# A change to a kernel

A Trainium2 kernel in Tile. Each change is traced through the code before it is run; then its result is given, and at the end why.

## The inputs

From the reference program:

~~~python
D_MODEL = 1024
BATCH = 1
SEQ = 1024
DEPTH = 2
N_A_LAYERS = DEPTH // 2
N_B_LAYERS = DEPTH - N_A_LAYERS
RET_HEADS = 4
RET_QK_DIM = 256
RET_V_DIM = 512
RET_WIDTH = RET_HEADS * RET_V_DIM
RET_QK_WIDTH = RET_HEADS * RET_QK_DIM
RET_CHUNK = 128
ROPE_BASE = 10000.0
SB_HEADS = 8
SB_QK_DIM = 128
SB_V_DIM = 256
SB_QK_WIDTH = SB_HEADS * SB_QK_DIM
SB_WIDTH = SB_HEADS * SB_V_DIM
SB_BLOCK = 128
EPS = 1e-6
kernel_name = "yoco_retention_stickbreaking_hybrid"
_drawn_inputs = setup_inputs
def setup_inputs(seed: int = 0) -> dict:
    key = jax.random.key(seed)
    ks = jax.random.split(key, 12)
    d = D_MODEL
    ret_in_cols = 2 * RET_QK_WIDTH + 2 * RET_WIDTH
    sb_in_cols = SB_QK_WIDTH + SB_WIDTH
    kv_cols = SB_QK_WIDTH + SB_WIDTH
    def gain(k, shape):
        return 1.0 + 0.02 * jax.random.normal(k, shape, jnp.float32)
    def dense(k, shape, fan_in):
        return jax.random.normal(k, shape, jnp.float32) * (fan_in ** -0.5)
    return {
        "x": jax.random.normal(ks[0], (BATCH, SEQ, d), jnp.float32),
        "ret_norm_pre": gain(ks[1], (N_A_LAYERS, d)),
        "ret_w_in": dense(ks[2], (N_A_LAYERS, d, ret_in_cols), d),
        "ret_w_out": dense(ks[3], (N_A_LAYERS, RET_WIDTH, d), RET_WIDTH),
        "ret_norm_post": gain(ks[4], (N_A_LAYERS, d)),
        "kv_norm": gain(ks[5], (d,)),
        "w_kv": dense(ks[6], (d, kv_cols), d),
        "sb_norm_pre": gain(ks[7], (N_B_LAYERS, d)),
        "sb_w_in": dense(ks[8], (N_B_LAYERS, d, sb_in_cols), d),
        "sb_w_out": dense(ks[9], (N_B_LAYERS, SB_WIDTH, d), SB_WIDTH),
        "sb_norm_post": gain(ks[10], (N_B_LAYERS, d)),
    }
def setup_inputs(seed=0):
    import zlib
    import numpy as np
    out = dict(_drawn_inputs(seed))
    spreads = {}
    factors = {'ret_norm_post': 3.309, 'kv_norm': 4.223, 'sb_norm_pre': 4.375, 'sb_norm_post': 5.052}
    for name, (base, spread) in spreads.items():
        noise = np.random.default_rng([zlib.crc32(name.encode()), seed]).standard_normal(out[name].shape)
        drawn = base * np.exp(spread * noise) if base else spread * noise
        out[name] = __import__('jax').numpy.asarray(drawn.astype(out[name].dtype))
    for name, factor in factors.items():
        out[name] = (out[name] * factor).astype(out[name].dtype)
    return out
~~~

## The kernel

This version passes the check below. Parts that the changes do not touch are left out, as marked.

~~~python
import math
from contextlib import ExitStack
import numpy as np
import concourse.bass as bass
import concourse.tile as tile
from concourse import mybir
from concourse._compat import with_exitstack
F32 = mybir.dt.float32
F32R = mybir.dt.float32r
AF = mybir.ActivationFunctionType
ALU = mybir.AluOpType
D = 1024
SEQ = 1024
HT = 512
NH = 4
QK = 256
VD = 512
NPAIR = 4
# ... lines 19 to 21 left out
LEAD = 2
QSCALE = 1.0 / math.sqrt(128.0)
G_PRE, G_POST, G_KV, G_SB, G_SBPOST = range(5)
# ... lines 25 to 37 left out
    def __init__(self, pool, shape, dt, name, tag=None, bufs=None, psum=False, dram=False):
        self.pool, self.shape, self.dt, self.name, self.tag, self.bufs = pool, list(shape), dt, name, tag, bufs
        self.psum, self.dram = psum, dram
        self.real, self.log, self.users, self.left = None, [], 0, 0
        self.at = None
        n = math.prod(self.shape[1:])
        self.grain = 64 if n > 64 else 1
        self.view = View(self, (), np.arange(n, dtype=np.int32).reshape([1] + self.shape[1:]))
    def ap(self):
        if self.real is None:
            kw = dict(tag=self.tag, bufs=self.bufs) if self.bufs else {}
            self.real = self.pool.tile(self.shape, self.dt, name=self.name, **kw)
        return self.real
class View:
    def __init__(self, tile, chain, cells):
        self.tile, self.chain, self.cells = tile, chain, cells
# ... lines 54 to 89 left out
    def ap(self):
        x = self.tile.ap()
        for name, a, kw in self.chain:
            x = x[a[0]] if name == "__getitem__" else getattr(x, name)(*a, **kw)
        return x
# ... lines 95 to 112 left out
    def __init__(self, nc):
        self.nc, self.ops, self.last_weights, self.placed = nc, [], None, set()
        for e, name in enumerate(ENGINES):
            setattr(self, name, Engine(self, e, name))
    def tile(self, pool, shape, dt, name, tag=None, **kw):
        t = Tile(pool, shape, dt, name, tag=tag, **kw)
        if tag is None or tag not in self.placed:
            self.placed.add(tag)
            t.ap()
        return t.view
    def add(self, engine, method, args, kw):
        o = Op()
        o.i, o.engine, o.method, o.args, o.kw = len(self.ops), engine, method, args, kw
# ... lines 126 to 150 left out
        small = sum(1 for x in ins[1:] if x.size() <= 4 < n)
# ... lines 152 to 197 left out
    def __init__(self, rec, e, name):
        self._rec, self._e, self._name = rec, e, name
    def __getattr__(self, method):
        return lambda *a, **kw: self._rec.add(self._e, method, a, kw)
def in_turn_of_buffers(ops):
# ... lines 203 to 206 left out
    live, placed, put, waiting = {}, [None] * len(ops), [], []
# ... lines 208 to 237 left out
class Plan:
# ... lines 239 to 255 left out
        for seq in self.turn.values():
# ... lines 257 to 263 left out
        late = [0.0] * len(self.ops)
# ... lines 265 to 273 left out
    def run(self, late, look=True):
# ... lines 275 to 286 left out
        ahead = {tag: list(seq) for tag, seq in self.turn.items()}
        left = {t: len(u) for t, u in self.users.items()}
        last = dict.fromkeys(self.users, 0.0)
# ... lines 290 to 293 left out
        order = []
# ... lines 295 to 387 left out
    def best(self, rounds=3):
# ... lines 389 to 395 left out
        for _ in range(rounds):
            late = self.limits(when, t + 9000.0)
            order, start, end = self.run(late)
# ... lines 399 to 406 left out
def trunk(ctx, tc, xT, wts, gains, trig, ident_in, cols, grow_in, out):
    nc = rec = Recorder(tc.nc)
    sb = ctx.enter_context(tc.tile_pool(name="sb", bufs=1))
    ps = ctx.enter_context(tc.tile_pool(name="ps", bufs=1, space=bass.MemoryType.PSUM))
    dr = ctx.enter_context(tc.tile_pool(name="dr", bufs=1, space=bass.MemoryType.DRAM))
    BUFS = dict(b=28, f=25, w=7, small=24, col=8, ma=2, mb=2, z=2, o=2)
    GROUP = dict(xh="b", v="b", A="b", AT="b", S="b", ko="b", sgn="b", sc0="b", sc1="b", sc2="f", sc3="f", raw="b", wraw="f", f2="f",
                 sg="f", vo="f", tab="f", acc="f", qk="w", oT="w", whl="w", op="w", on="w")
    cnt = [0]
    def S(tag, shape, dt=F32):
        cnt[0] += 1
        group = GROUP.get(tag, tag)
        return rec.tile(sb, [128] + list(shape), dt, f"{tag}{cnt[0]}", tag=group, bufs=BUFS[group])
    def PS(tag):
        cnt[0] += 1
        return rec.tile(ps, [128, 512], F32, f"p{tag}{cnt[0]}", tag=tag, bufs=BUFS[tag], psum=True)
    def DRAM(name, dt):
        return rec.tile(dr, [128, 1024], dt, name, dram=True)
# ... lines 425 to 428 left out
    def dma(dst, src, eng=nc.sync):
        eng.dma_start(dst.bitcast(F32), src.bitcast(F32))
    V, A_, G, MM = nc.vector, nc.scalar, nc.gpsimd, nc.tensor.matmul
# ... lines 432 to 441 left out
    onesr = rec.tile(sb, [128, 128], F32R, "onesr")
    ones = rec.tile(sb, [128, 128], F32, "ones")
    V.memset(ones[:], 1.0)
    V.tensor_copy(onesr[:], ones[:])
    rouse = PS("z")
    for _ in range(8):
        MM(rouse[:].rearrange("p (a b) -> p a b", a=4), onesr[:], onesr[:].unsqueeze(1).broadcast_to([128, 4, 128]), start=True, stop=True)
    banks4 = ("ma", "ma", "mb", "mb")
    def late_constants():
        dma(ident[:], ident_in)
        dma(cc[:], cols)
        V.tensor_scalar(ncc[:], cc[:, 0:16], -1.0, None, ALU.mult)
# ... lines 454 to 468 stand in the diff
        MM(p, lh, rl, start=False, stop=False, **kw)
        MM(p, ll, rh, start=False, stop=stop, **kw)
    class Chunks(list):
        def __init__(self, chunks, pre=None):
            super().__init__(chunks)
            self.pre = pre
        def __getitem__(self, i):
            x = super().__getitem__(i)
            return Chunks(x, None if i.start else self.pre) if isinstance(i, slice) else x
        def __add__(self, other):
            turn = self[-2]
            def both():
                other.pre()
                turn()
            return Chunks(list(self)[:-2] + [both, self[-1]] + list(other), self.pre)
    def ahead(n, make):
        box = {}
        def get(u):
            if u < n and u not in box:
# ... lines 488 to 603 stand in the diff
            if nxt and nxt.pre and i == len(main) - 2:
                nxt.pre()
            m()
            for k, (steps, lead, tail) in enumerate(sides):
                n = len(main) - lead - tail
                upto = min(len(steps), len(steps) * max(0, i + 1 - lead) // n)
                while done[k] < upto:
                    steps[done[k]]()
                    done[k] += 1
    def sumsq(acc, src, c, eng):
        if not acc:
            acc.append(S("acc", [512]))
            A_.activation(acc[0][:], src, AF.Square)
        else:
            t = S("f2", [512])
            A_.activation(t[:], src, AF.Square)
            eng.tensor_tensor(acc[0][:], acc[0][:], t[:], ALU.add)
    def rstd_col(acc):
        p = PS("z")
        for b in range(4):
            MM(p[:, b:b + 1], acc[:, 128 * b:128 * b + 128], ones[:, 0:1], start=True, stop=True)
        ms = S("small", [4])
        V.tensor_scalar(ms[:], p[:, 0:4], 1.0 / D, EPS, ALU.mult, ALU.add)
        col = S("col", [4])
        G.tensor_tensor(col[:], ms[:], mhalf[:, 0:4], ALU.pow)
        return col
    def diag(col):
        d = hl("sgn")
        for b in range(4):
            n = slice(128 * b, 128 * b + 128)
            V.tensor_scalar(d[:, 0, n], ident[:], col[:, b:b + 1], None, ALU.mult)
            V.scalar_tensor_tensor(d[:, 1, n], ident[:], col[:, b:b + 1], f32(d[:, 0, n]), ALU.mult, ALU.subtract)
        return d
# ... lines 637 to 649 left out
    def keep_row(d):
        p = PS("z")
        for l in range(2):
            MM(p[:], onesr[:], d[:, l, :], start=l == 0, stop=l == 1)
        row = S("acc", [512])
        A_.activation(row[:], p[:], AF.Copy)
        return row
    def split(dst, src, scale=None):
        if scale is None:
            A_.activation(dst[0], src, AF.Copy)
            V.tensor_tensor(dst[1], src, f32(dst[0]), ALU.subtract)
        else:
            A_.activation(dst[0], src, AF.Copy, scale=scale)
            V.scalar_tensor_tensor(dst[1], src, scale, f32(dst[0]), ALU.mult, ALU.subtract)
# ... lines 664 to 670 stand in the diff
    aqk_d = [[[rec.tile(dr, [128, 512], F32, f"aqk{t}{h}{n}", dram=True) for n in range(4)] for h in range(NH)] for t in range(2)]
# ... lines 672 to 677 stand in the diff
    def a_prep():
        X = Ctx()
        X.op = {n: [None] * 4 for n in range(1, 8)}
        X.u = {7: [None] * 4, 2: [None] * 4}
        X.raw = [[None] * 4, [None] * 4]
        X.acc, X.col, X.d, X.row = [None, None], [None, None], [None, None], [None, None]
        X.cos, X.sin, X.big = [None, None], [None, None], {}
        def tables():
            for t in range(2):
                X.cos[t], X.sin[t] = S("tab", [512]), S("tab", [512])
                dma(X.cos[t][:], trig[0, :, HT * t:HT * t + HT])
                dma(X.sin[t][:], trig[1, :, HT * t:HT * t + HT])
        def hi_lo(x, src, scale=None):
# ... lines 691 to 695 left out
        def load(t, i, parts=(1, 0)):
            if X.raw[t][i] is None:
                X.raw[t][i] = S("S", [2, 512])
            raw = X.raw[t][i]
            for c in parts:
                k = 128 * (i + 4 * c)
                for o, w in ((0, 128), (128, 384)) if t and i == 0 and c else ((0, 512),):
                    dma(raw[:, c, o:o + w], xT[k:k + 128, HT * t + o:HT * t + o + w])
# ... lines 704 to 729 left out
        def col(t):
# ... lines 731 to 733 left out
        def row(t):
            X.row[t] = keep_row(X.d[t])
# ... lines 736 to 768 left out
        X.load, X.unnormed, X.squares, X.tables = load, unnormed, squares, tables
        X.stat = [[lambda f=f, t=t: f(t) for f in (col, dia, row)] for t in range(2)]
        X.late = [lambda f=f, i=i: f(i) for f in (op56, op34, op27) for i in range(4)]
        X.op1 = [lambda i=i: op1(i) for i in range(4)]
        return X
    def rope(x1, x2, cos, sin):
        t1, t2, t3, t4 = [S("f2", [512]) for _ in range(4)]
# ... lines 776 to 782 left out
    class AHead:
        def __init__(self, t, h):
            self.t, self.h = t, h
# ... lines 786 to 803 left out
        def scores(self):
# ... lines 805 to 816 left out
            def score(jb):
# ... lines 818 to 824 left out
                G.affine_select(s[:, :, 0:128], f32(s[:, :, 0:128]), [[0, 2], [1, 128]], ALU.is_ge, 0.0,
                                base=0, channel_multiplier=-1)
# ... lines 827 to 830 left out
        def mix(self):
# ... lines 832 to 857 left out
            def o(ib):
# ... lines 859 to 863 left out
                blocks = range(ib + 1) if self.t or ib < 3 else (3,)
# ... lines 865 to 883 left out
            late = []
# ... lines 885 to 891 left out
            def first():
# ... lines 893 to 901 left out
        def gate(self):
            box = {}
            def step(ib):
# ... lines 905 to 907 left out
                V.tensor_tensor(on, on, self.sg[ib][:], ALU.mult)
                pt = PS("z")
                il = slice(128 * ib, 128 * ib + 128)
                for e in range(4):
                    nc.tensor.transpose(pt[:, 128 * e:128 * e + 128], on[:, 128 * e:128 * e + 128], ident[:])
                A_.activation(o[:, :, il], pt[:].rearrange("p (e n) -> p e n", e=4), AF.Copy)
                if ib == 3:
# ... lines 915 to 923 stand in the diff
        def pieces(self, x):
            return x[:, 0, :], x[:, 1, :]
        def weights(self, n, i):
            def load(j, half):
                raw = S("raw", [1024])
                dma(raw[:], wts[self.base + 8 * j + 4 * half + i])
                return raw
            def plus(a, b):
                V.tensor_tensor(a[:], a[:], b[:], ALU.add)
                return a
            w = S("whl", [2, 1024], F32R)
            if n in (1, 2, 4):
                a = load(*{1: (0, 0), 2: (0, 1), 4: (1, 1)}[n])
            elif n == 7:
                a = plus(load(1, 0), load(0, 0))
            elif n == 6:
                a = self.s[i]
            elif n == 5:
                a = self.s[i] = plus(load(1, 0), load(1, 1))
            else:
                a = plus(self.s[i], load(0, 0))
                a = plus(load(0, 1), a)
            split(self.pieces(w), a[:])
            return w
# ... lines 948 to 954 stand in the diff
                a = load(*{1: (1, 0), 2: (1, 1), 3: (0, 1)}[n])
            elif n in (5, 7):
                a, b = (load(1, 0), load(0, 0)) if n == 5 else (load(0, 1), load(0, 0))
                V.tensor_tensor(a[:], a[:], b[:], ALU.subtract)
                if n == 5:
                    self.x[i] = a
            else:
                a, b = self.x[i], load(0, 1) if n == 6 else load(1, 1)
# ... lines 963 to 970 stand in the diff
                k[n, b] = S("f2", [512])
                A_.activation(k[n, b][:], p[:], AF.Copy)
            elif n == 6:
                u, y = S("f2", [512]), self.y(0, 0, b)
                V.tensor_tensor(u[:], p[:], k[1, b][:], ALU.add)
                V.tensor_tensor(y, u[:], k[3, b][:], ALU.add)
                k[6, b] = u
                self.put(0, 0, b, y)
            elif n == 7:
                u, y = k[6, b], self.y(0, 1, b)
                V.tensor_tensor(u[:], p[:], u[:], ALU.add)
                V.scalar_tensor_tensor(y, u[:], -1.0, k[5, b][:], ALU.mult, ALU.subtract)
                self.put(0, 1, b, y)
            elif n == 4:
                y = self.y(1, 1, b)
                V.scalar_tensor_tensor(y, p[:], -1.0, k[6, b][:], ALU.mult, ALU.subtract)
                self.put(1, 1, b, y)
            else:
# ... lines 989 to 998 stand in the diff
                self.get(at)
                self.get(at + 1)
                if i == 0 and n != 3:
                    self.banks[n] = [PS(tag) for tag in banks4]
            w, x = self.get(at)
            banks = self.banks[5 if n == 3 else n]
# ... lines 1005 to 1011 stand in the diff
        def chunks(self, *which):
            first = self.units.index((which[0], 0))
            return Chunks([lambda n=n, i=i, kk=kk: self.chunk(n, i, kk) for n in which for i in range(4) for kk in range(2)],
                          lambda: self.get(first))
    def a_post(t, acc, hold):
        box = {}
        def stat1():
            box["col"] = rstd_col(acc[0])
        def stat2():
            box["d"] = short_row(box["col"]) if t else diag(box["col"])
        def row():
            box["rows"] = psum_row(box["d"]) if t else keep_row(box["d"])
            box["acc"] = S("acc", [512])
        def load(k):
            y, raw = box[k] = hold[k % 4][:, k // 4], S("tab", [512])
            dma(raw[:], xT[128 * k:128 * k + 128, HT * t:HT * t + HT])
        def add(k):
            c2, c = divmod(k, 2)
            y, raw = box[k]
            V.scalar_tensor_tensor(y[:], y[:], gcol(G_POST, k), box["rows"][:], ALU.mult, ALU.mult)
            V.tensor_tensor(y[:], y[:], raw[:], ALU.add)
            dma(h_d[t][c2][:, 512 * c:512 * c + 512], y[:])
# ... lines 1034 to 1039 left out
                V.tensor_tensor(box["acc"][:], box["acc"][:], raw[:], ALU.add)
# ... lines 1041 to 1043 left out
    def in_turn(n, lead, load, add, square=None):
# ... lines 1045 to 1056 left out
    def pair(k):
        if k % 3 == 2:
            return S("tab", [512]), S("tab", [512])
        x = S("S", [2, 512])
        return x[:, 0], x[:, 1]
    def c_stats(t):
        box = {}
        def dia():
            box["d"] = short_row(colh[t]) if t else diag(colh[t])
        def row():
            rowh[t] = psum_row(box["d"]) if t else keep_row(box["d"])
        return [dia, row]
    def h_rows(t, i, hold):
        raw = hold[t][i]
        V.tensor_tensor(raw[:], raw[:], rowh[t][:].unsqueeze(1).broadcast_to([128, 2, 512]), ALU.mult)
        return raw
    def c_prep(hold):
        X = Ctx()
        X.op = {n: [None] * 4 for n in range(1, 8)}
        X.raw = [None] * 4
        X.big = {}
# ... lines 1078 to 1086 left out
        def early(i, c):
# ... lines 1088 to 1090 left out
        def rows(i):
            a, b = X.raw[i], h_rows(1, i, hold)
            t6 = S("f2", [512])
            V.tensor_tensor(a[:, 0], a[:, 0], b[:, 0], ALU.subtract)
            V.scalar_tensor_tensor(t6[:], a[:, 0], -1.0, b[:, 1], ALU.mult, ALU.subtract)
            V.scalar_tensor_tensor(a[:, 1], t6[:], -1.0, a[:, 1], ALU.mult, ALU.subtract)
            hi_lo(6, i, t6[:])
            X.raw[i] = a, b
# ... lines 1099 to 1108 left out
        return X, [lambda i=i: early(i, 1) for i in range(4)], [lambda i=i: early(i, 0) for i in range(4)], \
            [lambda f=f, i=i: f(i) for f in (rows, fives, sevens, rest) for i in range(4)]
    class Group:
        def __init__(self, base, kind, gain, X, banks, order, early=(), keep=True, alone=False):
# ... lines 1113 to 1127 left out
        def left(self, n, i):
# ... lines 1129 to 1134 left out
            def load(j, half, kt):
                raw = S("wraw", [512])
                dma(raw[:], wts[self.base + 4 * j + 2 * half + kt // 2, :, 512 * (kt % 2):512 * (kt % 2) + 512])
                return raw[:]
# ... lines 1139 to 1180 left out
        def put(self, t, j, b, src, sign):
            kind = self.kind
            if self.turned:
                t = 1 - t
            scale = None if sign > 0 else -1.0
# ... lines 1186 to 1192 left out
            elif kind in "KQ":
                h = 4 * j + b
                if kind == "Q":
                    scale = QSCALE * sign
# ... lines 1197 to 1211 left out
        def chunks(self, *which):
            kept, early = self.kept, self.early
# ... lines 1214 to 1220 left out
            def scaled(n, b, x, res=None):
                c = kept[n, b]
                res = res or c
                if self.raw:
                    col = self.X.col[0 if n == 7 else 1][:, b:b + 1]
# ... lines 1226 to 1233 left out
            def done(n, b, p):
# ... lines 1235 to 1267 left out
            def chunk(n, i, kk):
                at = self.units.index((n, i))
# ... lines 1270 to 1280 left out
                banks = self.banks[self.onto.get(n, n)]
                fresh = n in self.starts
                x = (self.X.u if self.raw and n in early else self.X.op)[n][kt]
                if self.base == 0 and n == 2 and kt < 2:
                    cl = slice(512 * kk, 512 * kk + 512)
# ... lines 1286 to 1289 left out
                for b in range(4):
                    p = banks[b]
                    if self.kind[0] in "Vvg":
                        bl, cl = slice(128 * b, 128 * b + 128), slice(512 * kk, 512 * kk + 512)
                        mm3(p[:], x[:, 0, bl], x[:, 1, bl], w[:, 0, cl], w[:, 1, cl], fresh and kt == 0, kt == 3, goes_on=not fresh)
                    else:
                        cl = slice(512 * kk + 128 * b, 512 * kk + 128 * b + 128)
                        mm3(p[:], w[:, 0, cl], w[:, 1, cl], x[:, 0, :], x[:, 1, :], fresh and kt == 0, kt == 3, goes_on=not fresh)
                if kt == 3:
                    for b in range(4):
                        done(n, b, banks[b])
            first, last = self.units.index((which[0], 0)), self.units.index((which[-1], 1))
            return Chunks([lambda n=n, i=i, kk=kk: chunk(n, i, kk) for n in which for i in range(2) for kk in range(2)],
# ... lines 1303 to 1316 stand in the diff
                dma(flat(x), kq_d[self.t][self.pr][n][:])
            if self.t:
                self.ko = hl("ko")
                dma(flat(self.ko), kq_d[0][self.pr][hh][:])
            if hh == 0:
                self.v = []
                for b in range(4):
                    x = S("v", [2, 2, 256], F32R)
                    dma(x[:].rearrange("p h l e -> p (h l e)"), v_d[self.t][self.pr][b][:])
                    self.v.append(x)
        def rows(self, hh):
            box = {}
            def row(tb, part):
# ... lines 1330 to 1332 left out
                K, Q, off = self.kq[hh], self.kq[2 + hh], self.off
# ... lines 1334 to 1353 left out
        def mix(self, hh):
            blocks = ([(0, s) for s in range(4)] if self.t else []) + [(1, s) for s in range(4)]
            nb = len(blocks)
            at, vv = [None] * nb, [None] * nb
            box = {}
            def turn(i):
# ... lines 1360 to 1372 left out
                tl = slice(128 * t0, 512)
                split((at[i][:, 0, tl], at[i][:, 1, tl]), p[:, tl])
            def mul(i):
                own, s = blocks[i]
                tl = slice(128 * s if own else 0, 512)
                if i == 0:
                    box["po"] = [PS("o"), PS("o")]
                    box["g"] = []
                    for e in range(2):
                        g = S("sg", [512])
                        dma(g[:], g_d[self.t][self.pr][2 * hh + e][:])
                        box["g"].append(g)
                vh, vl = vv[i]
                for e in range(2):
                    el = slice(128 * e, 128 * e + 128)
                    mm3(box["po"][e][:, tl], vh[:, el], vl[:, el], at[i][:, 0, tl], at[i][:, 1, tl], i == 0, i == nb - 1)
            def step(i):
                if i < nb:
                    turn(i)
# ... lines 1392 to 1430 stand in the diff
            if tb == 0:
# ... lines 1432 to 1481 stand in the diff
        def go(main, sides=None):
            if pend:
                m, s = pend.pop()
                merge(m, *(s() if s else []), nxt=main)
# ... lines 1486 to 1499 stand in the diff
            def sides():
                x = [(U[k].mix() + U[k].give + U[k].gate(), 0, 0)]
                if k < 7:
                    x.append((U[k + 1].scores(), 0, 0))
                return x
            return sides
        main = groups[0].chunks(2)
        X.load(1, 0, (1,))
        X.unnormed(1, 0)
        main.pre()
# ... lines 1510 to 1522 left out
        go(groups[4].chunks(7), lambda: [(X.late[:4], 0, 0)])
        for at, group in enumerate(groups):
            if at == 0:
                go(group.chunks(*order[0]), lambda: [(X.late[4:], 0, 4)])
            elif at == 5:
                go(group.chunks(1, 2))
                go(group.chunks(6), lambda: [(U[0].scores(), 0, 0)])
                for k, n in enumerate((7, 4, 5, 3)):
                    go(group.chunks(n), unit(k))
            else:
                if at == 2:
# ... lines 1534 to 1540 stand in the diff
        X, load, plain, late = c_prep(hold)
        post0, post1 = a_post(0, acc[0], hold[0]), []
        go(Y.chunks(4), lambda: [(post0[:9], 0, 0)])
# ... lines 1544 to 1592 stand in the diff
        rec.emit(order)
def _shape_constants():
    half = QK // 2
    inv = (np.float32(1.0) / (np.float32(10000.0) ** (np.arange(half, dtype=np.float32) / np.float32(half)))).astype(np.float32)
    ang = (np.arange(SEQ, dtype=np.float32)[None, :] * inv[:, None]).astype(np.float32)
    trig = np.stack([np.cos(ang.astype(np.float64)), np.sin(ang.astype(np.float64))]).astype(np.float32)
    cols = np.zeros((128, 32), np.float64)
    p = np.arange(128, dtype=np.float64)
    for h in range(NH):
        for b in range(4):
            lg = math.log1p(-(2.0 ** (-5.0 - h)))
            t = 128 * b + p
            cols[:, 4 * h + b] = np.exp(-lg * t)
            cols[:, 16 + 4 * h + b] = EPS * 256.0 * np.exp(-2.0 * lg * t)
# ... lines 1607 to 1616 stand in the diff
    from concourse.bass_utils import run_bass_kernel_spmd
    x = np.asarray(x)
    wi, wo = np.asarray(ret_w_in)[0], np.asarray(ret_w_out)[0]
    wk, si, so = np.asarray(w_kv), np.asarray(sb_w_in)[0], np.asarray(sb_w_out)[0]
# ... lines 1621 to 1635 stand in the diff
    ins = {
        "xT": np.ascontiguousarray(x[0].T),
        "wts": np.ascontiguousarray(np.concatenate(units)),
        "gains": np.ascontiguousarray(gains.transpose(2, 0, 1).reshape(128, 40)),
        "trig": trig,
        "ident": ident,
        "cols": cols,
        "grow": np.ascontiguousarray(np.broadcast_to(np.asarray(sb_norm_post).reshape(1, D), (128, D))),
    }
    nc = bacc.Bacc("TRN2", target_bir_lowering=False, num_devices=1, dynamic_dma_scratch_size=1024)
    arrays, args = {}, []
# ... lines 1647 to 1655 stand in the diff
~~~

## The check

Each version is built for the chip and then run in the instruction-level simulator with its race detector on. The run must end, and the outputs must be finite and agree with the reference within bounds. A version can fail by a data race, a semaphore race, a deadlock, NaN or inf, wrong values, a read of memory that it has not written, or a refusal by the build. The simulator fills memory that was never written with NaN and refuses most reads of bytes that still belong to an earlier tile. Tile gives a tile its slot at its first write; tiles of one tag take their slots in the order in which the code first writes them, while other ready work may be reordered; a deadlock over slots is found when the kernel is built.

## Change 1, to the kernel above

~~~diff
--- before.py
+++ after.py
@@ -454,15 +454,6 @@
         V.tensor_copy(identr[:], ident[:])
     def gcol(which, c):
         return gn[:, which * 8 + c:which * 8 + c + 1]
-    def unit(idx, gain=None):
-        w = S("whl", [2, 1024], F32R)
-        for c in range(2):
-            o = 512 * c
-            raw = S("wraw", [512])
-            dma(raw[:], wts[idx, :, o:o + 512])
-            for a, b, g in [(p[0] - o, p[1] - o, p[2]) for p in gain if o <= p[0] < o + 512] if gain else [(0, 512, None)]:
-                split((w[:, 0, o + a:o + b], w[:, 1, o + a:o + b]), raw[:, a:b], g)
-        return w
     def mm3(p, lh, ll, rh, rl, start, stop, goes_on=False):
         kw = dict(skip_group_check=True) if goes_on else {}
         MM(p, lh, rh, start=start, stop=False, **kw)
@@ -488,116 +479,6 @@
                 box[u] = make(u)
             return box.get(u)
         return get
-    def proj(base, xh, typ, evac, gain=None):
-        box = {}
-        get = ahead(4, lambda kk: unit(base + kk, gain(kk) if gain else None))
-        def chunk(j):
-            kk, half, c = j // 4, j // 2 % 2, j % 2
-            i = 2 * kk + c
-            if j == 0:
-                box["b"] = [PS(n) for n in banks4]
-            w, x, banks = get(kk), xh[i], box["b"]
-            if j % 4 == LEAD:
-                get(kk + 1)
-            for b in (2 * half, 2 * half + 1):
-                bl = slice(128 * b, 128 * b + 128)
-                if typ == "N":
-                    n = slice(512 * c + 128 * b, 512 * c + 128 * b + 128)
-                    mm3(banks[b][:], w[:, 0, n], w[:, 1, n], x[:, 0, :], x[:, 1, :], i == 0, i == 7)
-                else:
-                    n = slice(512 * c, 512 * c + 512)
-                    mm3(banks[b][:], x[:, 0, bl], x[:, 1, bl], w[:, 0, n], w[:, 1, n], i == 0, i == 7)
-            if j >= 12 and c:
-                evac(2 * half, banks)
-        return Chunks([lambda j=j: chunk(j) for j in range(16)], lambda: get(0))
-    def outproj(base, oT, y_d, first, acc=None, tags=None, hold=None):
-        box = {}
-        get = ahead(4, lambda ng: unit(base + ng))
-        def sum_so_far(c):
-            if hold is None:
-                y = S("f2", [512])
-            else:
-                if c < 4:
-                    hold.append(S("S", [2, 512]))
-                y = hold[c % 4][:, c // 4]
-            if not first:
-                dma(y[:], y_d[c])
-            return y
-        sums = ahead(8, sum_so_far)
-        def chunk(j):
-            c, half = divmod(j, 2)
-            ng, b = divmod(c, 2)
-            w = get(ng)
-            if j % 4 == LEAD:
-                get(ng + 1)
-            if half == 0:
-                box["p"] = PS(tags[c % 4] if tags and c < 4 else banks4[c % 4])
-                sums(c)
-                if not first:
-                    sums(c + 1)
-                    sums(c + 2)
-            p, y = box["p"], sums(c)
-            for e in (2 * half, 2 * half + 1):
-                n = slice(256 * e + 128 * b, 256 * e + 128 * b + 128)
-                mm3(p[:], w[:, 0, n], w[:, 1, n], oT()[e][:, 0, :], oT()[e][:, 1, :], e == 0, e == 3)
-            if half == 0:
-                return
-            if first:
-                A_.activation(y[:], p[:], AF.Copy)
-            else:
-                V.tensor_tensor(y[:], p[:], y[:], ALU.add)
-            if hold is None:
-                dma(y_d[c], y[:])
-            if acc is not None:
-                sumsq(acc, y[:], c, G if hold is None else V)
-        def pre():
-            get(0)
-            if not first:
-                sums(0)
-                sums(1)
-        return Chunks([lambda j=j: chunk(j) for j in range(16)], pre)
-    def outproj_rows(base, oT, y_d, first, done=None):
-        box = {}
-        get = ahead(4, lambda u: unit(base + u))
-        def sum_so_far(c):
-            y = S("f2", [512])
-            if not first:
-                dma(y[:], y_d[c])
-            return y
-        sums = ahead(8, sum_so_far)
-        def chunk(j):
-            c, half = divmod(j, 2)
-            nh, tb = divmod(c, 4)
-            w = get(2 * nh + half)
-            if tb == 2:
-                get(2 * nh + half + 1)
-            if half == 0:
-                box["p"] = PS(banks4[c % 4])
-                sums(c)
-                if not first:
-                    sums(c + 1)
-                    sums(c + 2)
-            p, y, tl = box["p"], sums(c), slice(128 * tb, 128 * tb + 128)
-            for e in range(2):
-                x, n = oT()[2 * half + e], slice(512 * e, 512 * e + 512)
-                k = 2 * half + e
-                mm3(p[:], x[:, 0, tl], x[:, 1, tl], w[:, 0, n], w[:, 1, n], k == 0, k == 3)
-            if half == 0:
-                return
-            if first:
-                A_.activation(y[:], p[:], AF.Copy)
-            else:
-                V.tensor_tensor(y[:], p[:], y[:], ALU.add)
-            if done:
-                done(nh, tb, y)
-            else:
-                dma(y_d[c], y[:])
-        def pre():
-            get(0)
-            if not first:
-                sums(0)
-                sums(1)
-        return Chunks([lambda j=j: chunk(j) for j in range(16)], pre)
     def merge(main, *sides, nxt=None):
         done = [0] * len(sides)
         for i, m in enumerate(main):
@@ -664,7 +545,6 @@
     def flat(x):
         return x[:, :, :].rearrange("p a b -> p (a b)")
     st_d = [[DRAM(f"st{h}{d}", F32R) for d in range(2)] for h in range(NH)]
-    y_d = [[rec.tile(dr, [128, 512], F32, f"y{t}{c}", dram=True) for c in range(8)] for t in range(2)]
     h_d = [[DRAM(f"h{t}{c}", F32) for c in range(4)] for t in range(2)]
     o_d = [[[DRAM(f"o{t}{h}{n}", F32) for n in range(2)] for h in range(NH)] for t in range(2)]
     av_d = [[[rec.tile(dr, [128, 512], F32, f"av{t}{h}{b}", dram=True) for b in range(4)] for h in range(NH)] for t in range(2)]
@@ -672,6 +552,7 @@
     ag_d = [[[rec.tile(dr, [128, 512], F32, f"ag{t}{h}{b}", dram=True) for b in range(4)] for h in range(NH)] for t in range(2)]
     kq_d = [[[DRAM(f"kq{t}{p}{n}", F32R) for n in range(4)] for p in range(NPAIR)] for t in range(2)]
     v_d = [[[DRAM(f"v{t}{p}{b}", F32R) for b in range(4)] for p in range(NPAIR)] for t in range(2)]
+    oc_d = [[[DRAM(f"oc{t}{p}{n}", F32) for n in range(2)] for p in range(NPAIR)] for t in range(2)]
     g_d = [[[rec.tile(dr, [128, 512], F32, f"g{t}{p}{f}", dram=True) for f in range(4)] for p in range(NPAIR)] for t in range(2)]
     class Ctx:
         pass
@@ -915,9 +796,9 @@
                     for n in range(2):
                         dma(o_d[self.t][self.h][n][:], o[:, 2 * n:2 * n + 2].rearrange("p a b -> p (a b)"))
             return [lambda ib=ib: step(ib) for ib in range(4)]
-    class AOut:
-        def __init__(self, base, hold, acc):
-            self.base, self.hold, self.acc = base, hold, acc
+    class Out:
+        def __init__(self, base, o_d, turned, y, put):
+            self.base, self.o_d, self.turned, self.y, self.put = base, o_d, turned, y, put
             self.units = [(n, i) for n in (1, 5, 3, 6, 7, 4, 2) for i in range(4)]
             self.get = ahead(28, lambda at: (self.weights(*self.units[at]), self.operand(*self.units[at])))
             self.banks, self.kept, self.s, self.x = {}, {}, {}, {}
@@ -948,7 +829,7 @@
         def operand(self, n, i):
             def load(t, half):
                 raw = S("raw", [1024])
-                dma(raw[:], o_d[t][2 * half + i // 2][i % 2][:])
+                dma(raw[:], self.o_d[t][2 * half + i // 2][i % 2][:])
                 return raw
             x = S("op", [2, 1024], F32R)
             if n in (1, 2, 3):
@@ -963,8 +844,6 @@
                 V.scalar_tensor_tensor(a[:], a[:], -1.0, b[:], ALU.mult, ALU.subtract)
             split(self.pieces(x), a[:])
             return x
-        def put(self, t, j, b, y):
-            sumsq(self.acc[t], y, 4 * j + b, V)
         def done(self, n, b, p):
             k = self.kept
             if n in (1, 5, 3):
@@ -989,10 +868,6 @@
                 y = self.y(1, 0, b)
                 V.tensor_tensor(y, p[:], k[1, b][:], ALU.add)
                 self.put(1, 0, b, y)
-        def y(self, t, j, b):
-            if self.hold[t][b] is None:
-                self.hold[t][b] = S("S", [2, 512])
-            return self.hold[t][b][:, j]
         def chunk(self, n, i, kk):
             at = self.units.index((n, i))
             if kk == 0:
@@ -1005,7 +880,8 @@
             sl = slice(512 * kk, 512 * kk + 512)
             for b in range(4):
                 cl = slice(512 * kk + 128 * b, 512 * kk + 128 * b + 128)
-                mm3(banks[b][:], w[:, 0, cl], w[:, 1, cl], x[:, 0, sl], x[:, 1, sl], n != 3 and i + kk == 0, i == 3 and kk == 1, goes_on=n == 3)
+                l, r = (x, w) if self.turned else (w, x)
+                mm3(banks[b][:], l[:, 0, cl], l[:, 1, cl], r[:, 0, sl], r[:, 1, sl], n != 3 and i + kk == 0, i == 3 and kk == 1, goes_on=n == 3)
             if i == 3 and kk == 1:
                 for b in range(4):
                     self.done(n, b, banks[b])
@@ -1303,14 +1179,9 @@
                           lambda: self.get(first))
     class CPair:
         def __init__(self, t, pr):
-            self.t, self.pr, self.base, self.off = t, pr, 112 + 16 * t + 4 * pr, HT * t
-            self.oT = [None] * 4
+            self.t, self.pr, self.off = t, pr, HT * t
             self.A = [[], []]
             self.kq = [None] * 4
-        def out(self, y_d, acc=None, done=None):
-            if self.t:
-                return outproj_rows(self.base, lambda: self.oT, y_d, self.pr == 0, done)
-            return outproj(self.base, lambda: self.oT, y_d, self.pr == 0, acc)
         def load(self, hh):
             for n in (hh, 2 + hh):
                 x = self.kq[n] = hl("ko")
@@ -1392,39 +1263,14 @@
                 if i >= SKEW:
                     mul(i - SKEW)
             def gate():
+                o = S("S", [2, 512])
                 for e in range(2):
-                    j = 2 * hh + e
-                    g = box["g"][e]
-                    V.tensor_tensor(g[:], box["po"][e][:], g[:], ALU.mult)
-                    if e == 0:
-                        self.o = S("oT", [2, 2, 512], F32R)
-                    x = self.oT[j] = self.o[:, e]
-                    split((x[:, 0, :], x[:, 1, :]), g[:])
+                    V.tensor_tensor(o[:, e], box["po"][e][:], box["g"][e][:], ALU.mult)
+                dma(oc_d[self.t][self.pr][hh][:], o[:].rearrange("p a b -> p (a b)"))
             return [lambda i=i: step(i) for i in range(nb + SKEW)] + [gate]
-    def c_post(t, y_d, acc):
-        box = {}
-        def stat1():
-            box["col"] = rstd_col(acc[0])
-        def stat2():
-            box["d"] = diag(box["col"])
-        def row():
-            box["rows"] = keep_row(box["d"])
-        def load(k):
-            c2, c = divmod(k, 2)
-            y, raw = box[k] = pair(k)
-            dma(y[:], y_d[k])
-            dma(raw[:], h_d[t][c2][:, 512 * c:512 * c + 512])
-        def add(k):
-            y, raw = box[k]
-            V.scalar_tensor_tensor(y[:], y[:], gcol(G_SBPOST, k), box["rows"][:], ALU.mult, ALU.mult)
-            V.tensor_tensor(y[:], y[:], raw[:], ALU.add)
-            dma(out[128 * k:128 * k + 128, HT * t:HT * t + HT], y[:])
-        return [stat1, stat2, row] + in_turn(8, 2, load, add)
-    def finish():
+    def finish(t):
         ht, box, parts = [], {}, [None] * 4
         def fetch():
-            box["g"] = S("A", [1024])
-            dma(box["g"][:], grow_in)
             for _ in range(4):
                 ht.append(S("A", [1024]))
         def turn(nh, tb):
@@ -1432,50 +1278,39 @@
                 box["h"] = []
                 for c2 in (2 * nh, 2 * nh + 1):
                     h = S("A", [1024])
-                    dma(h[:], h_d[1][c2][:])
+                    dma(h[:], h_d[t][c2][:])
                     box["h"].append(h)
             p = PS("z")
             for k in range(4):
                 o = 512 * (k % 2) + 128 * tb
                 nc.tensor.transpose(p[:, 128 * k:128 * k + 128], box["h"][k // 2][:, o:o + 128], ident[:])
             A_.activation(ht[tb][:, 512 * nh:512 * nh + 512], p[:], AF.Copy)
-        def write(y, r, h, rows):
-            V.scalar_tensor_tensor(y[:], y[:], r[:], h, ALU.mult, ALU.add)
-            dma(rows, y[:])
-        scaled = {}
         def done(nh, tb, y):
-            ms, q = S("small", [1]), S("f2", [512])
-            A_.activation(q[:], y[:], AF.Square, scale=1.0 / math.sqrt(D), accum_out=ms[:])
-            if nh:
-                m0, y0 = parts[tb]
-                r = S("col", [4])
-                A_.activation(ms[:], ms[:], AF.Sqrt, bias=m0[:])
-                V.reciprocal(r[:, 0:1], ms[:])
-            else:
+            if not gain:
+                gain.append(S("A", [1024]))
+                dma(gain[0][:], grow_in)
+            ms, q, cl = S("small", [1]), S("f2", [512]), slice(512 * nh, 512 * nh + 512)
+            A_.activation(q[:], y, AF.Square, scale=1.0 / math.sqrt(D), accum_out=ms[:])
+            if parts[tb] is None:
                 if tb == 0:
                     A_.activation(warm[:, 0:1], ms[:], AF.Sqrt)
                 V.tensor_scalar(ms[:], ms[:], EPS, None, ALU.add)
-            both = None
-            if tb < 2:
-                if nh == 0:
-                    scaled[tb] = S("A", [1024])
-                both = scaled[tb]
-                z = both[:, 512 * nh:512 * nh + 512]
-            else:
-                z = S("f2", [512])
-            V.tensor_tensor(z[:], y[:], box["g"][:, 512 * nh:512 * nh + 512], ALU.mult)
-            if nh == 0:
+                z = S("A", [1024])
+                V.tensor_tensor(z[:, cl], y, gain[0][:, cl], ALU.mult)
                 parts[tb] = ms, z
                 return
-            y = z
-            rows = out.rearrange("(t h) c -> t h c", h=2)[128 * tb:128 * tb + 128, :, HT:]
-            if both is None:
-                write(y0, r[:, 0:1], ht[tb][:, 0:512], rows[:, 0])
-                write(y, r[:, 0:1], ht[tb][:, 512:1024], rows[:, 1])
-            else:
-                V.scalar_tensor_tensor(both[:], both[:], r[:, 0:1], ht[tb][:], ALU.mult, ALU.add)
-                dma(rows, both[:].rearrange("p (h c) -> p h c", h=2))
+            m0, z = parts[tb]
+            r = S("col", [4])
+            A_.activation(ms[:], ms[:], AF.Sqrt, bias=m0[:])
+            V.reciprocal(r[:, 0:1], ms[:])
+            V.tensor_tensor(z[:, cl], y, gain[0][:, cl], ALU.mult)
+            rows = out[HT * t + 128 * tb:HT * t + 128 * tb + 128, :]
+            for c in (1 - nh, nh) if t and tb >= 2 else (None,):
+                n = slice(512 * c, 512 * c + 512) if c is not None else slice(0, 1024)
+                V.scalar_tensor_tensor(z[:, n], z[:, n], r[:, 0:1], ht[tb][:, n], ALU.mult, ALU.add)
+                dma(rows[:, n], z[:, n])
         return [fetch] + [lambda nh=nh, tb=tb: turn(nh, tb) for nh in range(2) for tb in range(4)], done
+    gain = []
     colh, rowh = [None, None], [None, None]
     def run():
         pend = []
@@ -1486,14 +1321,14 @@
             if main is not None:
                 pend.append((main, sides))
         sets = (banks4, ("z", "z", "o", "o"))
-        def make_groups(base, kinds, X, early, keep, last=(2, 1, 6, 5, 3, 7, 4)):
-            order = [tuple(n for n in ((1, 2, 6, 5, 7, 3, 4) if at < 5 else last) if n not in early[at]) for at in range(6)]
-            return order, [Group(base + 8 * at, kind, gain, X, sets[::-1] if at % 2 and at < 5 else sets, order[at], early[at], keep[at], at == 5 and last[0] == 1)
+        def make_groups(base, kinds, X, early, keep, alone):
+            order = [tuple(n for n in ((1, 2, 6, 7, 4, 5, 3) if at in alone else (1, 2, 6, 5, 7, 3, 4)) if n not in early[at]) for at in range(6)]
+            return order, [Group(base + 8 * at, kind, gain, X, sets[::-1] if at % 2 and at not in alone else sets, order[at], early[at], keep[at], at in alone)
                            for at, (kind, gain) in enumerate(kinds)]
         X = a_prep()
         kinds = (("v0", None), ("g0", None), ("k", None), ("q", None), ("v1", None), ("g1", None))
         early = ((2, 7), (2, 7), (), (), (2, 7), ())
-        order, groups = make_groups(0, kinds, X, early, (True, False, True, True, False, True), (1, 2, 6, 7, 4, 5, 3))
+        order, groups = make_groups(0, kinds, X, early, (True, False, True, True, False, True), (5,))
         order[4] = (1, 6, 4, 5, 3)
         U = [AHead(t, h) for t, h in ((0, 0), (1, 0), (0, 1), (1, 1), (0, 2), (0, 3), (1, 2), (1, 3))]
         def unit(k):
@@ -1534,7 +1369,11 @@
                     X.tables()
                 go(group.chunks(*order[at]))
         hold, acc = [[None] * 4 for _ in range(2)], [[], []]
-        Y = AOut(48, hold, acc)
+        def held(t, j, b):
+            if hold[t][b] is None:
+                hold[t][b] = S("S", [2, 512])
+            return hold[t][b][:, j]
+        Y = Out(48, o_d, False, held, lambda t, j, b, y: sumsq(acc[t], y, 4 * j + b, V))
         for k, n in enumerate((1, 5, 3, 6)):
             go(Y.chunks(n), unit(4 + k))
         go(Y.chunks(7))
@@ -1544,49 +1383,38 @@
         go(Y.chunks(2), lambda: [(post0[9:] + c_stats(0) + load, 0, 0)])
         kinds = (("K", G_KV), ("Q", G_SB), ("V0", G_KV), ("G0", G_SB), ("V1", G_KV), ("G1", G_SB))
         early = ((2,), (2,), (2,), (2,), (2,), (2,))
-        order, groups = make_groups(64, kinds, X, early, (False,) * 6)
+        order, groups = make_groups(64, kinds, X, early, (False,) * 6, (4, 5))
         post = a_post(1, acc[1], hold[1])
         steps = [[(post[:3], 2, 0)], [(plain + post[3:6], 0, 0)], [(post[6:9], 0, 0)], [(post[9:], 0, 0)], [(c_stats(1), 0, 0)], [(late[:2], 0, 0)]]
         for at in range(6):
             go(groups[at].chunks(2), lambda at=at: steps[at])
-        P = [[CPair(t, p) for p in range(NPAIR)] for t in range(2)]
-        for at, group in enumerate(groups):
-            if at < 5:
-                go(group.chunks(*order[at]), (lambda: [(late[2:], 0, 16)]) if at == 0 else None)
-            else:
-                go(group.chunks(*order[at][:-2]))
-                go(group.chunks(7), lambda: [(P[0][0].rows(0) + P[0][0].mix(0), 0, 0)])
-                go(group.chunks(4), lambda: [(P[0][0].rows(1) + P[0][0].mix(1), 0, 0), (P[0][1].rows(0), 0, 0)])
+        heads = [(0, 0), (0, 1), (1, 0), (1, 1), (0, 2), (0, 3), (1, 2), (1, 3)]
+        P = {h: CPair(*h) for h in heads}
+        seq = [(h, hh) for h in heads for hh in range(2)]
+        def head(k):
+            h, hh = seq[k]
+            x = [(P[h].mix(hh), 0, 0)]
+            if k + 1 < len(seq):
+                h, hh = seq[k + 1]
+                x.append((P[h].rows(hh), 0, 0))
+            return x
+        for at, group in enumerate(groups[:4]):
+            go(group.chunks(*order[at]), (lambda: [(late[2:], 0, 16)]) if at == 0 else None)
+        for at, first in ((4, 0), (5, 4)):
+            n = order[at]
+            go(groups[at].chunks(n[0]), None if first else lambda: [(P[seq[0][0]].rows(0), 0, 0)])
+            for k in range(4):
+                go(groups[at].chunks(n[k + 1]), lambda k=k: head(first + k))
+            go(groups[at].chunks(n[5]))
+        turns, done = zip(*[finish(t) for t in range(2)])
+        Y = Out(112, oc_d, True, lambda t, j, b: S("f2", [512])[:], lambda t, j, b, y: done[t](j, b, y))
+        for k, n in enumerate((1, 5, 3, 6)):
+            for half in range(2):
+                go(Y.chunks(n)[4 * half:4 * half + 4], lambda k=k, half=half: head(8 + 2 * k + half))
+        go(Y.chunks(7), lambda: [(turns[0], 0, 1)])
+        go(Y.chunks(4), lambda: [(turns[1], 0, 0)])
+        go(Y.chunks(2))
         go(None)
-        heads = [(0, 0), (0, 1), (1, 0), (0, 2), (1, 1), (0, 3), (1, 2), (1, 3)]
-        fill = [None, (0, 0), (0, 1), (1, 0), (0, 2), (1, 1), (0, 3), (1, 2)]
-        seq = [(t, p, hh) for t, p in heads for hh in range(2)]
-        acc, post = [], []
-        turns, done = finish()
-        for k, (t, p, hh) in enumerate(seq):
-            if k < 2:
-                continue
-            steps = P[t][p].mix(hh)
-            rows = []
-            if k + 1 < len(seq):
-                t1, p1, hh1 = seq[k + 1]
-                rows = P[t1][p1].rows(hh1)
-            f = fill[k // 2]
-            if f is None:
-                merge(steps, (rows, 0, 0))
-                continue
-            if hh == 0:
-                out_c = P[f[0]][f[1]].out(y_d[f[0]], acc if f == (0, 3) else None)
-                out_c.pre()
-            side = []
-            if k >= 14:
-                side = post[:6] if k == 14 else post[6:]
-            merge(out_c[:8] if hh == 0 else out_c[8:], (steps, 0, 0), (rows, 0, 0), (side, 0, 0), (turns if k == 15 else [], 0, 0))
-            if f == (0, 3) and hh == 1:
-                post = c_post(0, y_d[0], acc)
-        last = P[1][3].out(y_d[1], done=done)
-        last.pre()
-        merge(last)
     run()
     end, order, start = Plan(in_turn_of_buffers(rec.ops)).best()
     with tc.manual_schedule():
@@ -1607,10 +1435,6 @@
     return trig, np.eye(128, dtype=np.float32), cols.astype(np.float32)
 def _in_units(w):
     return w.reshape(4, 2, 128, 512).transpose(0, 2, 1, 3).reshape(4, 128, 1024)
-def _out_units(w):
-    return w.reshape(4, 128, 4, 256).transpose(2, 1, 0, 3).reshape(4, 128, 1024)
-def _row_units(w):
-    return w.reshape(2, 2, 128, 2, 512).transpose(3, 0, 2, 1, 4).reshape(4, 128, 1024)
 def kernel(x, ret_norm_pre, ret_w_in, ret_w_out, ret_norm_post, kv_norm, w_kv,
            sb_norm_pre, sb_w_in, sb_w_out, sb_norm_post):
     import concourse.bacc as bacc
@@ -1621,15 +1445,11 @@
     units = []
     for a in (2048, 4096, 1024, 0, 3072, 5120):
         units += [_in_units(wi[:, a:a + 512]), _in_units(wi[:, a + 512:a + 1024])]
-    for j in range(2):
-        for half in range(2):
-            units.append(_in_units(wo[1024 * half:1024 * half + 1024, 512 * j:512 * j + 512]))
+    blocks = [(slice(1024 * half, 1024 * half + 1024), slice(512 * j, 512 * j + 512)) for j in range(2) for half in range(2)]
+    units += [_in_units(wo[b]) for b in blocks]
     for w, a in ((wk, 0), (si, 0), (wk, 1024), (si, 1024), (wk, 2048), (si, 2048)):
         units += [_in_units(w[:, a:a + 512]), _in_units(w[:, a + 512:a + 1024])]
-    for p in range(NPAIR):
-        units.append(_out_units(so[512 * p:512 * p + 512]))
-    for p in range(NPAIR):
-        units.append(_row_units(so[512 * p:512 * p + 512]))
+    units += [_in_units(so[b]) for b in blocks]
     gains = np.stack([np.asarray(g).reshape(8, 128) for g in
                       (ret_norm_pre, ret_norm_post, kv_norm, sb_norm_pre, sb_norm_post)])
     trig, ident, cols = _shape_constants()
@@ -1647,9 +1467,8 @@
     for name, a in ins.items():
         arrays[f"in_{name}_dram"] = a
         args.append(nc.dram_tensor(f"in_{name}_dram", a.shape, mybir.dt.from_np(a.dtype), kind="ExternalInput").ap())
-    args.append(nc.dram_tensor("out_0_dram", (D, SEQ), F32, kind="ExternalOutput").ap())
+    args.append(nc.dram_tensor("out_0_dram", (SEQ, D), F32, kind="ExternalOutput").ap())
     with tile.TileContext(nc) as tc:
         trunk(tc, *args)
     r = run_bass_kernel_spmd(nc, [arrays], core_ids=[0])
-    o = r.results[0]["out_0_dram"]
-    return np.concatenate([o[:, :HT].T, o[:, HT:].reshape(HT, D)])[None]
+    return r.results[0]["out_0_dram"][None]
~~~

### Trace

1. The diff, in order.
- `unit`, `proj`, `outproj` and `outproj_rows` go, and with them `y_d`.
- `oc_d[t][p][n]` arrives: DRAM, [128, 1024] F32.
- `AOut` becomes `Out(base, o_d, turned, y, put)`; the matmul operands swap when `turned`.
- `CPair.gate` writes one `S` tile (group `b`) and stores it to `oc_d`; `out`, `oT` and `c_post` go.
- `finish(t)` is built per half, with `gain`, `ht` and `z` in tag `A` (group `b`).
- `make_groups` takes `alone`. C groups 4 and 5 are alone, and heads run beside both.
- The second projection is seven products. Host units and the output shape change.

2. Does the turned product compute the right thing? Host units have two k-chunks of 512 columns, and an `oc_d` row has two feature chunks of 512 tokens. Not turned: `w[:, 0, cl]` is stationary and gives columns × tokens. Turned: `x[:, 0, cl]` is stationary with `w[:, 0, sl]` moving, with `cl` = 512·kk+128·b, giving 128 tokens × 512 columns in one bank. For i=0, kk=0, b=3, `cl` is 384:512, inside chunk 0; for kk=1, b=3 it is 896:1024. The shapes are legal.

3. Do operand and weight index the same contraction rows? `self.o_d[t][2 * half + i // 2][i % 2]` with half=1, i=3 reads `oc_d[t][3][1]`, features 512·3+256 = 1792 onward. The unit from `so[1024*half:...]` with i=3 starts at 1024+768 = 1792. They match. `gate` stores e=0,1 as 128-feature chunks, the same order as the unit's inner chunks.

4. Is each `oc_d` tile written before it is traced as read? `seq` has (0,0),(0,1),(1,0),(1,1) as heads 0..7, then (0,2),(0,3),(1,2),(1,3) as 8..15. Product 1 reads (t=1, half 0), heads 4..7, all in group 5. Product 5 reads half 0 of both. Product 3 reads `oc_d[0][2..3]`, heads 8..11, merged with products 1 and 5. The prefetch of (3,0) during (5,3) needs head 8 only. Product 4 reads `load(1, 1)`, heads 12..15, merged by the end of product 6. Product 7 lies between. No read is early.

5. Late binding: `lambda k=k: head(first + k)` leaves `first` free, and `go` delays the call by one. For k=3 of group 4, the call comes at `go(groups[at].chunks(n[5]))`, still with first=0. The first item's lambda reads `seq[0]` only. The slices `[4*half:4*half+4]` give `pre` for start 0 and None for start 4, which `if nxt and nxt.pre` accepts. Closed.

6. `order[4]` and `order[5]` are (1,6,7,4,5,3), six entries: n[0], four with heads, n[5]. Heads 0..7 need V0 and G0, which are groups 2 and 3, and pairs 0 and 1 only. Head 7 also builds rows of (0,2), whose `v_d` comes from group 4. Closed.

7. The epilogue. Puts come as (0,0) at product 6, (0,1) at 7, (1,1) at 4, (1,0) at 2. For t=1, nh=1 comes first: `parts[tb] is None` allocates `z` and writes columns 512:1024. The second put fills 0:512 before the full read. `for c in (1 - nh, nh)` covers both halves. `rows = out[HT*t+128*tb...]` matches (SEQ, D). `ht` for t=0 is traced beside product 7, whose puts come in its final chunk; tail 1 on 8 chunks makes the nine steps finish in chunk index 6. For t=1 the tail is 0: the side steps of chunk index 7 follow `m()`, so `done` at the last chunk could precede a turn. But product 4's puts only open `parts` and never read `ht`; product 2 reads it later. Closed.

8. Space in group `b`, 28 slots. What is live there when heads run? `xh`, `v`, `A`, `AT`, `S`, `ko`, `sgn`, `sc0`, `sc1` and `raw` share it. `X.op = {n: [None] * 4 for n in range(1, 8)}` gives seven operands of four tiles, 28 in all, each read by every C group through `self.X.op ... [n][kt]`. The early `chunks(2)` of all six groups frees the four of product 2. That leaves 24 whose last reader is in group 5. The body of `hi_lo` in `c_prep`, with `X.big`, is left out, so some could sit in another group.

9. Before the change, heads began with `go(group.chunks(7), ...)` in group 5 under order (1,6,5,3,7,4): operands 1, 6, 5 and 3 had been released by their last use, leaving 8 live. Now `P[seq[0][0]].rows(0)` is traced beside group 4's product 1, when no operand except 2 has had its last use. With 24 in `b`, 4 slots are left. `load(0)` takes `hl("ko")` twice and four `S("v", ...)`, six tiles, before the `AT` tiles.

10. Could a group-5 matmul run ahead and free an operand? Tiles of one group are first written in code order. Group 5's `S("wraw")` in `f` comes after the heads' `S("sg")` of the same group. A fifth `b` tile waits for group 5's product 1. That product waits for weights behind the `sg` tiles in turn. The `sg` tiles themselves are plain DMA loads of `g_d` and can be written, but their slots come free only after `gate`, which needs `po`, which needs `v` and `AT`. Four heads of two `sg` in group 4, with the `z`/`o` PSUM turns of the same heads, also have to pass first. The chain closes into a cycle if the 24 operands are in `b`.

11. Could the operands be elsewhere? `b` at 4 KiB × 28 is 112 KiB, `f` at 2 KiB × 25 is 50, `w` at 8 KiB × 7 is 56: 218 KiB of the 224 active per partition on the Trainium skill's SBUF page. The only other place is `w`, where the weights need several slots. Two `xh` in each of three `w` slots would leave 18 in `b` and 10 free. A t=0 head wants 2 `ko`, 4 `v` and some `AT`. In group 5, heads (1,0) and (1,1) add `hl("ko")` from `kq_d[0]` and V of both halves, beside five operand sets at first. It stays tight or over.

12. Products 5, 3 and 6 of the second `Out` hold `self.s` and `self.x`, eight `raw` tiles, product 3 beside t=1 heads with current and next `v` (8), `ko` (3) and their rows. This is a second crowded place, uncounted because the `A` allocations are left out.

13. Weighing. Indices, orders, shapes and epilogue all close. The one fault found is slot exhaustion in `b`, when heads run beside group 4 while 24 shared operands still await group 5. It would be met while the kernel is built, as a cycle of slot waits. What holds it back from certainty is the omitted `hi_lo`. The forecast is a deadlock.

Verdict before the run: it deadlocks (chance of passing: 37 in 100).

### Result

The version passed the check.

## Why change 1 passed

A near version read memory that it had not written, or went out of bounds:

~~~text
RuntimeError: Attempt to read data for sbuf tensor A2773_15116 (id: 2242) accessed memory that's potentially conflicting with
  - raw2780_14913 (line 49, id: 2203)
~~~

From that version to this one:

~~~diff
--- before.py
+++ after.py
@@ -1412,5 +1412,5 @@
             for half in range(2):
                 go(Y.chunks(n)[4 * half:4 * half + 4], lambda k=k, half=half: head(8 + 2 * k + half))
-        go(Y.chunks(7), lambda: [(turns[0], 0, 0)])
+        go(Y.chunks(7), lambda: [(turns[0], 0, 1)])
         go(Y.chunks(4), lambda: [(turns[1], 0, 0)])
         go(Y.chunks(2))
~~~

The tight place is the second projection's first finish. `go(Y.chunks(7), lambda: [(turns[0], 0, 1)])` merges nine steps (`fetch` and eight turns) with eight chunks. `merge` runs `m()` before the side steps. With tail 1, `n` is 7, so at `i` = 6 `upto` reaches 9 and every turn is recorded before the last chunk. That chunk calls `self.put(0, 1, b, y)`, and so `done[0](1, b, y)`, whose second visit reads `ht[tb][:, n]` over all 1024 columns.

In the near version the tail is 0, so `n` is 8. At `i` = 6, `upto` is 9·7//8 = 7: `fetch` and six turns. The turns for `nh` = 1, `tb` = 2 and 3 come after `m()`, so the output arithmetic reads columns 512 to 1023 of `ht[2]` and `ht[3]` before any line has written them. The message names a read of `A2773_15116` in conflict with `raw2780_14913`; tags `A` and `raw` share group `b`. The `A` tile is likely one of these two. No later ordering can supply data to a read recorded before its write.

The other half needs no tail: `turns[1]` runs beside product 4, whose puts only open `parts`. Its `ht` is read in product 2. The rule comes from the code (trace order in `merge`) and the message.

On a chip. No chip run of this version is shown, and a pass in the simulator leaves that open.

The trace in hindsight. Steps 8 to 11 went wrong. Step 8 counted 24 remaining product operands from `X.op = {n: [None] * 4 for n in range(1, 8)}` and said that some could sit in another group; step 9 then placed all 24 in group `b`. That line gives a count of entries and no tag. The neighbouring `X.big = {}` left another placement open, and step 11 admitted one such placement. Step 10 then built a cycle on the unproved count, and step 13 ranked it above everything that had closed. The pass refutes the cycle; it does not show where each operand lies. Step 12 is a crowded place with a few counts and no total, so it supports no fault either.

Step 7 was sound and visited the real risk: it ran the nine steps against tail 1, finished them at chunk index 6, and separated the other half. It did not work out tail 0 for this half, which would have shown two turns falling after their reader and marked this as the riskiest access. The printed `upto` line was enough for that.

To carry over. When side steps are merged with chunks whose last one consumes their results, compute the step count reached before that last chunk, including the lead and tail. Do not forecast a slot cycle from a list of operands whose tag has not been established.
